# A change to a kernel

A Trainium2 kernel in Tile. Each change is traced through the code before it is run; then its result is given, and at the end why.

## The inputs

From the reference program:

~~~python
D_MODEL = 2048
BATCH = 1
SEQ = 256
DEPTH = 1
CHUNK = 64
MEM_LEN = 256
D_MIX = D_MODEL
D_POOL = D_MIX // 2
POOL_WINDOWS = (2, 4, 8, 16)
N_POOL_GROUPS = len(POOL_WINDOWS)
POOL_GROUP = D_POOL // N_POOL_GROUPS
D_GLA = D_MIX - D_POOL
GLA_HEADS = 4
GLA_DV = D_GLA // GLA_HEADS
GLA_DK = GLA_DV // 2
D_GLA_K = GLA_HEADS * GLA_DK
GLA_GATE_RANK = 16
GLA_GATE_TEMP = 16.0
XATTN_HEADS = 4
XATTN_HEAD_DIM = D_MODEL // XATTN_HEADS
D_FF = ((8 * D_MODEL // 3 + 255) // 256) * 256
RMS_EPS = 1e-6
IN_SPLITS = (D_POOL,
             D_POOL + D_GLA_K,
             D_POOL + 2 * D_GLA_K,
             D_POOL + 2 * D_GLA_K + D_GLA,
             D_POOL + 2 * D_GLA_K + 2 * D_GLA)
IN_COLS = D_POOL + 2 * D_GLA_K + 2 * D_GLA + GLA_GATE_RANK
kernel_name = "hymba_pool_gla_macaron_memxattn"
_drawn_inputs = setup_inputs
def setup_inputs(seed: int = 0) -> dict:
    key = jax.random.key(seed)
    ks = jax.random.split(key, 32)
    def dense(k, shape, fan_in):
        return jax.random.normal(k, shape, jnp.float32) * (fan_in ** -0.5)
    def gain(k, shape):
        return 1.0 + 0.02 * jax.random.normal(k, shape, jnp.float32)
    L = DEPTH
    return {
        "x": jax.random.normal(ks[0], (BATCH, SEQ, D_MODEL), jnp.float32),
        "mem": jax.random.normal(ks[1], (BATCH, MEM_LEN, D_MODEL), jnp.float32),
        "ffn1_norm": gain(ks[2], (L, D_MODEL)),
        "ffn1_w_gate": dense(ks[3], (L, D_MODEL, D_FF), D_MODEL),
        "ffn1_w_up": dense(ks[4], (L, D_MODEL, D_FF), D_MODEL),
        "ffn1_w_down": dense(ks[5], (L, D_FF, D_MODEL), D_FF),
        "mix_norm": gain(ks[6], (L, D_MODEL)),
        "w_in": dense(ks[7], (L, D_MODEL, IN_COLS), D_MODEL),
        "pool_w": dense(ks[8], (L, N_POOL_GROUPS, POOL_GROUP, POOL_GROUP), POOL_GROUP),
        "pool_scale": 1.0 + 0.1 * jax.random.normal(ks[9], (L, D_POOL), jnp.float32),
        "gla_w_a2": dense(ks[10], (L, GLA_GATE_RANK, D_GLA_K), GLA_GATE_RANK),
        "gla_b_a": 0.1 * jax.random.normal(ks[11], (L, D_GLA_K), jnp.float32),
        "gla_head_norm": gain(ks[12], (L, D_GLA)),
        "w_out": dense(ks[13], (L, D_MIX, D_MODEL), D_MIX),
        "xattn_norm": gain(ks[14], (L, D_MODEL)),
        "mem_norm": gain(ks[15], (L, D_MODEL)),
        "xattn_w_q": dense(ks[16], (L, D_MODEL, D_MODEL), D_MODEL),
        "xattn_w_kv": dense(ks[17], (L, D_MODEL, 2 * D_MODEL), D_MODEL),
        "xattn_w_o": dense(ks[18], (L, D_MODEL, D_MODEL), D_MODEL),
        "ffn2_norm": gain(ks[19], (L, D_MODEL)),
        "ffn2_w_gate": dense(ks[20], (L, D_MODEL, D_FF), D_MODEL),
        "ffn2_w_up": dense(ks[21], (L, D_MODEL, D_FF), D_MODEL),
        "ffn2_w_down": dense(ks[22], (L, D_FF, D_MODEL), D_FF),
        "final_norm": gain(ks[23], (D_MODEL,)),
    }
def setup_inputs(seed=0):
    import zlib
    import numpy as np
    out = dict(_drawn_inputs(seed))
    spreads = {}
    factors = {'ffn1_norm': 5.649,
     'mix_norm': 3.272,
     'gla_b_a': 3.692,
     'gla_head_norm': 8.0,
     'xattn_norm': 8.0,
     'mem_norm': 8.0,
     'ffn2_norm': 21.445,
     'final_norm': 8.263}
    for name, (base, spread) in spreads.items():
        noise = np.random.default_rng([zlib.crc32(name.encode()), seed]).standard_normal(out[name].shape)
        drawn = base * np.exp(spread * noise) if base else spread * noise
        out[name] = __import__('jax').numpy.asarray(drawn.astype(out[name].dtype))
    for name, factor in factors.items():
        out[name] = (out[name] * factor).astype(out[name].dtype)
    return out
~~~

## The kernel

This version passes the check below. Parts that the changes do not touch are left out, as marked.

~~~python
from contextlib import ExitStack
import concourse.bass as bass
import concourse.tile as tile
from concourse import mybir
from concourse.masks import make_identity
F32 = mybir.dt.float32
F32R = mybir.dt.float32r
AF = mybir.ActivationFunctionType
ALU = mybir.AluOpType
AX = mybir.AxisListType
PSUM = bass.MemoryType.PSUM
P = 128
D = 2048
S = 256
M = 256
FF = 5632
KT = D // P
NB = 512
CH = 64
H = 4
DK = 128
DV = 256
EPS = 1e-6
XHD = D // H
WINDOWS = (2, 4, 8, 16)
PAD = 16
G_FFN1, G_MIX, G_X, G_MEM, G_FFN2, G_PS, G_HN, G_BA, G_END = 0, 16, 32, 48, 64, 80, 88, 96, 100
class Stream:
    AHEAD = 2
    RAW = 3
    FIRST = 4
    def __init__(self):
        self.items = []
        self.units = []
        self.pending = []
    def _flush(self):
        due = [f for n, f in self.pending if n <= 0]
        self.pending = [(n, f) for n, f in self.pending if n > 0]
        self.items += [(None, f) for f in due]
    def op(self, f, after=0):
        self.pending.append((after, f))
        self._flush()
    def unit(self, load, f, split=None, prepare=None):
        self.items.append((len(self.units), f))
        self.units.append((load, split, prepare))
        self.pending = [(n - 1, h) for n, h in self.pending]
        self._flush()
    def emit(self, load, prepare, split):
        done, w, late = -1, {}, []
        for u, f in self.items:
            if u is None:
                f()
                continue
            ahead = min(u, 1) if u < self.FIRST else self.AHEAD
            while done < min(u + ahead, len(self.units) - 1):
                done += 1
                while late:
                    late.pop(0)()
                if done + 1 < len(self.units):
                    prepare(done + 1, self.units[done + 1][2])
                w[done], rest = split(done, self.units[done][1])
                def finish(done=done, rest=rest):
                    if rest:
                        rest()
                    if done + self.RAW < len(self.units):
                        load(done + self.RAW)
                if rest:
                    late.append(finish)
                else:
                    finish()
            f(*w.pop(u))
def build(ctx, tc, I, out):
    nc = tc.nc
    st = Stream()
    head = ctx.enter_context(tc.tile_pool(name="head", bufs=1))
    main = ctx.enter_context(tc.tile_pool(name="main", bufs=1))
    wpool = ctx.enter_context(tc.tile_pool(name="wpool", bufs=1))
    const = ctx.enter_context(tc.tile_pool(name="const", bufs=1))
    tmp = ctx.enter_context(tc.tile_pool(name="tmp", bufs=1))
    psum = ctx.enter_context(tc.tile_pool(name="psum", bufs=4, space=PSUM))
    scope = {"stack": None}
    def open_scope(name, shared=None):
        def f():
            scope["shared"] = shared or {}
            scope["stack"] = ExitStack()
            scope["pool"] = scope["stack"].enter_context(
                tc.tile_pool(name=name, bufs=1, reuse_waits="tile")
            )
        return f
    def close_scope():
        scope["stack"].close()
        scope["stack"] = None
    def ptile(name):
        return psum.tile([P, 2, NB], F32, tag="ps", name=name)
    def four(ps):
        return ps.rearrange("p a (b c) -> p (a b) c", c=S)
    cnt = [0]
    def uid(s):
        cnt[0] += 1
        return f"{s}{cnt[0]}"
    def ctile():
        return scope["pool"].tile([P, 2, S], F32, tag="c", name=uid("c"), bufs=2)
    def ttile():
        return scope["pool"].tile([P, 2, S], F32, tag="t", name=uid("t"), bufs=3)
    LINE = 32
    def whole_lines(pool, shape, dt, tag, name, bufs=1):
        n = 1
        for s in shape[1:]:
            n *= s
        t = pool.tile([shape[0], -(-n // LINE) * LINE], dt, tag=tag, name=name, bufs=bufs)[:, :n]
        if len(shape) == 3:
            t = t.rearrange("p (a b) -> p a b", b=shape[2])
        elif len(shape) == 4:
            t = t.rearrange("p (a b c) -> p a b c", b=shape[2], c=shape[3])
        return t
    def ctl(name, shape):
        return whole_lines(const, shape, F32, name, name)
    ident = head.tile([P, P], F32, tag="ident", name="ident")
    make_identity(nc, ident)
    ones = const.tile([P, P], F32, tag="ones", name="ones")
# ... lines 121 to 130 left out
    dram = ctx.enter_context(tc.tile_pool(name="dram", bufs=1, space=bass.MemoryType.DRAM))
    X = [dram.tile([S, 2 * NB], F32, tag=f"X{b}", name=f"X{b}") for b in range(2)]
    xs = main.tile([P, KT, 2, S], F32R, tag="xs", name="xs")
    ys = main.tile([P, KT, 2, S], F32R, tag="ys", name="ys")
    def gcol(i):
        return gains[:, i : i + 1]
    def bc(r, n=2):
        return r.unsqueeze(1).to_broadcast([P, n, r.shape[1]])
    def f32(ap):
        return ap.bitcast(F32)
    def spare_transposes(n):
        ps = ptile(uid("pwarm"))
        for _ in range(n):
            nc.tensor.transpose(ps[:, 0, :P], ident, ident)
    def rsqrt(dst, sums, n, w):
# ... lines 146 to 151 left out
        if w == 1:
            nc.vector.tensor_scalar(
                out=v, in0=v, scalar1=dst, scalar2=r, op0=ALU.mult, op1=ALU.add
            )
        else:
            nc.vector.tensor_tensor(out=v, in0=v, in1=dst, op=ALU.mult)
            nc.vector.tensor_tensor(out=v, in0=v, in1=r, op=ALU.add)
        return nc.vector.reciprocal(out=dst, in_=v)
    def diagonal(col):
        d = scope["pool"].tile([P, P], F32, tag="diag", name=uid("diag"), bufs=4)
        nc.vector.tensor_scalar_mul(d, ident, col)
        return d
    def spread(ps, t, d):
        nc.tensor.matmul(ps[:, t * P : (t + 1) * P], ones, d, start=True, stop=True)
    def split_scaled(dst, kt, src, scale):
        hi = nc.scalar.activation(dst[:, kt, 0, :], src, AF.Copy, scale=scale)
        lo = nc.vector.scalar_tensor_tensor(
            out=dst[:, kt, 1, :], in0=src, scalar=scale, in1=f32(dst[:, kt, 0, :]),
            op0=ALU.mult, op1=ALU.subtract,
        )
        return hi, lo
    latest = {}
    def in_turn(engine, f):
        if engine in latest:
            with tc.issue_after(latest[engine].ins):
                latest[engine] = f()
        else:
            latest[engine] = f()
    def behind_weights(f):
        with tc.issue_after(latest["vector"].ins), tc.issue_after(latest["scalar"].ins):
            return f()
    def among_weights(f):
        scalar, vector = behind_weights(f)
        latest["vector"] = vector
        if scalar is not None:
            latest["scalar"] = scalar
    def split_weights(hi, lo, src):
        in_turn("scalar", lambda: nc.scalar.copy(hi, src))
        in_turn("vector", lambda: nc.vector.tensor_tensor(
            out=lo, in0=src, in1=f32(hi), op=ALU.subtract
        ))
    def split(hi, lo, src):
        high = nc.scalar.copy(hi, src)
        return high, nc.vector.tensor_tensor(out=lo, in0=src, in1=f32(hi), op=ALU.subtract)
    def split_pair(dst, kt, src):
        split(dst[:, kt : kt + 2, 0, :], dst[:, kt : kt + 2, 1, :], src)
    def row_squares(src, c):
        for h in range(2):
            j = tmp.tile([P, S], mybir.dt.bfloat16, tag="q", name=uid("q"))
            nc.scalar.activation(j, src[h], AF.Square, accum_out=ss[:, h, c : c + 1])
    diag, rows = {}, {}
    def finish_norm(n, spread_too=True):
        nc.vector.tensor_reduce(out=sums, in_=ss[:, :, :n], axis=AX.X, op=ALU.add)
        done = rsqrt(Rcol, sums, D, 2)
        if spread_too:
            diag["R"] = [diagonal(Rcol[:, t : t + 1]) for t in range(2)]
        return done
    def spread_norm():
        ps = ptile(uid("ps"))
        for t in range(2):
            spread(ps[:, 0, :], t, diag["R"][t])
        R = rows["R"] = scope["pool"].tile([P, S], F32, tag="R", name=uid("R"))
        nc.vector.tensor_copy(R, ps[:, 0, :S])
    def joined(ps, dst, scale=None, first=False):
        c = ctile()
        nc.scalar.copy(c, ps[:, :, S:])
        add = nc.vector.tensor_tensor(out=dst, in0=ps[:, :, :S], in1=c, op=ALU.add)
        if first:
            latest["vector"] = add
        if scale is not None:
            nc.vector.tensor_tensor(out=dst, in0=dst, in1=bc(scale), op=ALU.mult)
    def block_a(srcs, act, evict, delays=(0, 1)):
        n_k = 4 * len(srcs)
        held = {}
        def unit(gi):
            def fn(wh, wl):
# ... lines 228 to 230 left out
                for kk in range(4):
# ... lines 232 to 234 left out
                    for n in range(4):
# ... lines 236 to 241 left out
                        for i, (o, w, x) in enumerate(parts):
                            nc.tensor.matmul(
                                o, w, x, start=k == 0 and i == 0, stop=last and i == 1
                            )
            return fn
# ... lines 247 to 250 left out
    def products(ps, act, k, h, wh, wl, first, last):
        tok = slice(h * P, (h + 1) * P)
        parts = [(act[:, k, 0, tok], wh), (act[:, k, 0, tok], wl), (act[:, k, 1, tok], wh)]
        for i, (a, w) in enumerate(parts):
            nc.tensor.matmul(ps, a, w, start=first and i == 0, stop=last and i == 2)
    def block_t(srcs, act, evict, delays=(0, 0), amid=None):
        n_k = 2 * len(srcs)
        held = {}
        def unit(gi):
            def fn(wh, wl):
                if gi == 0:
                    held["ps"] = [ptile(uid("pt")) for _ in range(2)]
                wh, wl = (w.rearrange("p (k j n) -> p k j n", j=2, n=NB) for w in (wh, wl))
                quarters = [(j, kk) for j in range(2) for kk in range(2)]
                if amid is not None and gi == 0:
                    quarters.sort(key=lambda q: q[1])
                for n, (j, kk) in enumerate(quarters):
                    if amid is not None and n == (1 if gi else 2):
                        amid(gi)
                    k = 2 * gi + kk
                    for h in range(2):
                        products(held["ps"][j][:, h, :], act, k, h, wh[:, kk, j], wl[:, kk, j],
                                 k == 0, k == n_k - 1)
            return fn
        for gi, src in enumerate(srcs):
            st.unit(src, unit(gi))
        for j in range(2):
            st.op(lambda j=j: evict(j, held["ps"][j]), delays[j])
    def jtile():
        return tmp.tile([P, NB], F32, tag="j", name=uid("j"))
    class Sums:
        def __init__(self, name, act, pairs, over):
            self.name, self.act, self.pairs, self.over = name, act, pairs, over
        def make(self, g):
            act, i = self.act, self.pairs.index(g)
            n = 3 if self.over else 4
            if i == 0:
                self.tile = scope["pool"].tile(
                    [P, len(self.pairs), 2, n, P], F32R, tag=self.name, name=uid(self.name)
                )
            a, k = jtile(), slice(2 * g, 2 * g + 2)
            nc.vector.tensor_tensor(
                out=a.rearrange("p (k s) -> p k s", k=2), in0=f32(act[:, k, 0, :]),
                in1=f32(act[:, k, 1, :]), op=ALU.add,
            )
            a = a.rearrange("p (n s) -> p n s", n=4)
            p11, p21, p12, p22 = (a[:, m] for m in range(4))
            nc.vector.tensor_tensor(out=p11, in0=p11, in1=p21, op=ALU.subtract)
            nc.vector.tensor_tensor(out=p21, in0=p22, in1=p21, op=ALU.subtract)
            nc.vector.scalar_tensor_tensor(
                out=p22, in0=p11, scalar=-1.0, in1=p22, op0=ALU.mult, op1=ALU.subtract
            )
            nc.vector.tensor_tensor(out=p12, in0=p12, in1=p22, op=ALU.add)
            done = split(self.tile[:, i, 0], self.tile[:, i, 1], a[:, 4 - n :])
            if self.over:
                done = split(act[:, 2 * g, 0, P:], act[:, 2 * g, 1, P:], p11)
            return done
        def parts(self, g):
            i, n = self.pairs.index(g), 3 if self.over else 4
            t = [[self.tile[:, i, p, m] for p in range(2)] for m in range(n)]
            return [[self.act[:, 2 * g, p, P:] for p in range(2)]] + t if self.over else t
    def seven_tile(tag, n, dt, u, bufs):
        name = f"{tag}{u}"
        tag, size, bufs = scope["shared"].get(tag, (tag, n, bufs))
        return scope["pool"].tile([P, size], dt, tag=tag, name=name, bufs=bufs)[:, :n]
    def add_weights(u, raw):
        t = seven_tile("T", 4 * NB, F32, u, 1)
        w = raw.rearrange("p (b n) -> p b n", n=NB)
        v = t.rearrange("p (b n) -> p b n", n=NB)
        for o, a, b in (
            (v[:, 0:2], w[:, 1:3], w[:, 0:1].to_broadcast([P, 2, NB])),
            (v[:, 2], v[:, 0], w[:, 2]),
            (v[:, 3], v[:, 2], w[:, 3]),
        ):
            in_turn("vector", lambda: nc.vector.tensor_tensor(out=o, in0=a, in1=b, op=ALU.add))
        return t
    def split_seven(u, raw, t):
        th, tl = (
            wpool.tile([P, 4 * NB], F32R, tag=n, name=f"{n}{u}", bufs=st.AHEAD + 1)
            for n in ("wh", "wl")
        )
        r = [seven_tile(n, 3 * NB, F32R, u, 2) for n in ("xh", "xl")]
        split_weights(*r, raw[:, NB:])
        split_weights(th, tl, t)
        parts = [x.rearrange("p (b n) -> p b n", n=NB) for x in (th, tl, *r)]
        return [parts], None
    def seven(banks, act, sums, g, fresh, ends, weights):
        th, tl, rh, rl = weights
        k0, k1, lo, hi = 2 * g, 2 * g + 1, slice(0, P), slice(P, S)
# ... lines 340 to 349 left out
        for n in order:
            (a, b), wh, wl = table[n]
            for j, (x, w) in enumerate(((a, wh), (a, wl), (b, wh))):
                nc.tensor.matmul(
                    banks[n], x, w, start=n in fresh and j == 0, stop=n in ends and j == 2
                )
    def block_s(srcs, act, sums, order, evict, merge=None, sevens=None):
        sevens = [g for g in order if g in (sevens or sums.pairs)]
        held, seen = {"banks": {}}, set()
        def banks(*names):
            t = ptile(uid("pt"))
            for i, n in enumerate(names):
                held["banks"][n] = t[:, i]
            return t
        def open_whole():
            if "ps" not in held:
                c = banks("P2", "P4")
                held["ps"] = (banks("P3", "P0"), c)
        def open_parts():
            held["parts"] = (banks("P1", "P6"), banks("P7", "P5"))
        names = {(1, 0): "P2", (1, 1): "P4", (0, 0): "P3", (0, 1): "P0"}
        def unit_s(g):
            def fn(weights):
                if g == sevens[0]:
                    open_parts()
                open_whole()
                fresh = {f"P{i}" for i in range(1, 8)} - seen
                seen.update(fresh)
                ends = ("P1", "P5", "P6", "P7") if g == sevens[-1] else ()
                seven(held["banks"], act, sums, g, fresh, ends, weights)
            return fn
        def unit_p(g):
            def fn(wh, wl):
                open_whole()
                wh, wl = (w.rearrange("p (k j n) -> p k j n", j=2, n=NB) for w in (wh, wl))
                for j in (1, 0):
                    for h in range(2):
                        n = names[j, h]
                        for kk in range(2):
                            products(held["banks"][n], act, 2 * g + kk, h, wh[:, kk, j],
                                     wl[:, kk, j], n not in seen and kk == 0,
                                     g == order[-1] and kk == 1)
                        seen.add(n)
            return fn
        def combine():
            e = held["e"] = scope["pool"].tile([P, 4, NB], F32, tag="sg", name=uid("sg"), bufs=2)
            a, b = held["parts"]
            nc.scalar.copy(e[:, 0], a[:, 0])
            nc.vector.tensor_tensor(out=e[:, 3], in0=a[:, 1], in1=e[:, 0], op=ALU.add)
            nc.vector.tensor_tensor(
                out=e[:, 1:3], in0=b, in1=e[:, 3:4].to_broadcast([P, 2, NB]), op=ALU.add
            )
            nc.vector.tensor_tensor(out=e[:, 3], in0=b[:, 1], in1=e[:, 1], op=ALU.add)
            if merge is not None:
                merge(e[:, 2:4], e[:, 0:2])
        def join(j):
            if merge is not None:
                evict(j, held["ps"][j])
                return
            e = held["e"][:, 0:2] if j else held["e"][:, 2:4]
            nc.vector.tensor_tensor(
                out=e, in0=held["ps"][j], in1=e, op=ALU.add if j else ALU.subtract
            )
            evict(j, e)
        for g in order:
            if g in sevens:
                st.unit(srcs[g], unit_s(g), split_seven, add_weights)
                if g == sevens[-1]:
                    st.op(combine)
            else:
                st.unit(srcs[g], unit_p(g))
        for j in (1, 0):
            st.op(lambda j=j: join(j))
    def block_b(srcs, act, evict, delay=0):
        n_k = 4 * len(srcs)
        held = {}
        def unit(gi):
            def fn(wh, wl):
                if gi == 0:
                    held["ps"] = ptile(uid("pb"))
                wh, wl = (w.rearrange("p (k n) -> p k n", n=NB) for w in (wh, wl))
                for kk in range(4):
                    k = 4 * gi + kk
                    for h in range(2):
                        products(held["ps"][:, h, :], act, k, h, wh[:, kk], wl[:, kk],
                                 k == 0, k == n_k - 1)
            return fn
        for gi, src in enumerate(srcs):
            st.unit(src, unit(gi))
        st.op(lambda: evict(held["ps"]), delay)
    def wload(dst, w, k0, n, n0, cols=NB):
        nc.sync.dma_start(
            dst, w[k0 * P : (k0 + n) * P, n0 : n0 + cols].rearrange("(k p) n -> p k n", p=P)
        )
    def wblock(w, n0, k0=0, nk=KT):
        def src(k):
            return lambda raw: wload(raw.rearrange("p (k n) -> p k n", n=NB), w, k, 4, n0)
        return [src(k0 + k) for k in range(0, nk, 4)]
    loaded = []
    def wwide(w, n0, k0=0, nk=KT):
        def src(k):
            def load(raw):
                raw = raw.rearrange("p (k n) -> p k n", n=2 * NB)
                if len(loaded) < 3:
                    for kk in range(2):
                        parts = (0, NB) if not loaded else (0,)
                        for c in parts:
                            n = 2 * NB // len(parts)
                            wload(raw[:, kk : kk + 1, c : c + n], w, k + kk, 1, n0 + c, n)
                else:
                    wload(raw, w, k, 2, n0, 2 * NB)
                next(first_loads, None)
                loaded.append(1)
            return load
        return [src(k0 + k) for k in range(0, nk, 2)]
    def wtwo(wa, wb, n0, k0=0, nk=KT):
        def src(k):
            def load(raw):
                raw = raw.rearrange("p (k j n) -> p k j n", j=2, n=NB)
                for j, w in enumerate((wa, wb)):
                    wload(raw[:, :, j, :], w, k, 2, n0)
            return load
        return [src(k0 + k) for k in range(0, nk, 2)]
    def gain_columns(names, queue):
        t = rows["gain"] = scope["pool"].tile([P, P], F32, tag="gain", name=uid("gain"), bufs=2)
        if len(names) > 1:
            behind_weights(lambda: nc.vector.memset(t, 0.0))
        for name, at, n in names:
            queue.dma_start(t[at : at + n, :], I[name].rearrange("o (k p) -> (o k) p", p=P))
    def turn_gains(lo, hi):
        ps = ptile(uid("pgain"))
        n = hi if lo == 0 else P
        nc.tensor.transpose(ps[:, 0, :n], rows["gain"][:n, :], ident[:n, :n])
        copied = nc.vector.tensor_copy(gains[:, lo:hi], ps[:, 0, lo:hi])
        if lo == 0:
            latest["vector"] = copied
    xrows = {}
    def x_tile(b):
        xrows[b] = scope["pool"].tile([P, 2, 2 * NB], F32, tag="sg", name=uid("x"), bufs=2)
        return xrows[b]
    def load_x(c):
        b = c // 4
        if c % 4 == 0:
            x_tile(b)
        at = (c % 4) * S
        nc.sync.dma_start(
            xrows[b][:, :, at : at + S],
            I["x"][0].rearrange("(h p) d -> p h d", p=P)[:, :, c * S : (c + 1) * S],
        )
    def first_load_order():
        for c in range(1, 8):
            load_x(c)
            yield
    first_loads = first_load_order()
    def x_cols(c, n):
        b = c // (2 * NB)
        return xrows[b][:, :, c - b * 2 * NB : c - b * 2 * NB + n]
    def x_chunk(c):
        v = ptile(uid("px"))[:, 0, :].rearrange("p (a b) -> p a b", a=2)
        k = 2 * c
        for j in range(2):
            for h in range(2):
                nc.tensor.transpose(
                    v[:, j, h * P : (h + 1) * P], x_cols((k + j) * P, P)[:, h], ident
                )
        for j in range(2):
            rows["parts", c, j] = split_scaled(xs, k + j, v[:, j, :], gcol(G_FFN1 + k + j))
        if c:
            latest["scalar"], latest["vector"] = rows["parts", c, 1]
    def amid_first(u):
        for c in ((1,), (2,), (3, 4))[u] if u < 3 else (u + 2,):
            if c < 8:
                x_chunk(c)
    def x_squares(c):
        with tc.issue_after(rows["parts", c, 1][0].ins):
            row_squares([x_cols(c * S, S)[:, h] for h in range(2)], c)
    def more_gains():
        gain_columns(
            [("mix_norm", G_MIX, 16), ("xattn_norm", G_X, 16), ("mem_norm", G_MEM, 16),
             ("ffn2_norm", G_FFN2, 16), ("pool_scale", G_PS, 8), ("gla_head_norm", G_HN, 8),
             ("gla_b_a", G_BA, 4)], nc.sync,
        )
    def fetch_x(b, src=None):
        t = x_tile(b)
        for h in range(2):
            rows_h = slice(h * P, (h + 1) * P)
            nc.sync.dma_start(
                t[:, h], X[b][rows_h, :] if src is None else src[rows_h, b * 2 * NB : (b + 1) * 2 * NB]
            )
    def store_x(b):
        for h in range(2):
            nc.sync.dma_start(X[b][h * P : (h + 1) * P, :], xrows[b][:, h])
    def residual(scale, b, last=1):
        def evict(j, ps):
            x = x_cols((2 * b + j) * NB, NB)
            nc.vector.scalar_tensor_tensor(
                out=x, in0=ps, scalar=scale, in1=x, op0=ALU.mult, op1=ALU.add
            )
            if j == last:
                store_x(b)
        return evict
    def early_parts(scale, b):
        def merge(minus, plus):
            for j, e, s in ((1, plus, scale), (0, minus, -scale)):
                x = x_cols((2 * b + j) * NB, NB)
                nc.vector.scalar_tensor_tensor(
                    out=x, in0=e, scalar=s, in1=x, op0=ALU.mult, op1=ALU.add
                )
        return merge
    def fold(c, gain):
        v = four(ptile(uid("px")))
        x = x_cols(c * NB, NB)
        for j in range(4):
            for h in range(2):
                nc.tensor.transpose(
                    v[:, j, h * P : (h + 1) * P], x[:, h, j * P : (j + 1) * P], ident
                )
        def parts():
            for j in range(4):
                done = split_scaled(xs, 4 * c + j, v[:, j, :], gcol(gain + 4 * c + j))
            return done
        among_weights(parts)
        for h in range(2):
            q = tmp.tile([P, NB], F32, tag="j", name=uid("j"))
            nc.scalar.activation(q, x[:, h], AF.Square, accum_out=ss[:, h, c : c + 1])
    Y_PAIRS, Y_ORDER, Y_SEVEN = (0, 4), ((1, 2, 3, 4, 0, 5, 6, 7), (1, 2, 0, 3, 4, 5, 6, 7)), ((0,), (0, 4))
    y_sums = Sums("ye", ys, Y_PAIRS, True)
    def make_y_sums(first=2):
        for g, after in zip(Y_PAIRS, (first, 4)):
            st.op(lambda g=g: among_weights(lambda: y_sums.make(g)), after)
    def into_x(w, act, scale, gain=None, k0=0, nk=KT, spread_too=True, src=None,
               sums=None):
        for b in range(2):
            st.op(lambda b=b: fetch_x(b, src), 2)
            cols = wwide(w, b * 2 * NB, k0, nk)
            if sums is None:
                block_t(cols, act, residual(scale, b))
            else:
                block_s(cols, act, sums, Y_ORDER[b], residual(scale, b, 0), early_parts(scale, b),
                        Y_SEVEN[b])
            if gain is not None:
                for j in range(2):
                    st.op(lambda c=2 * b + j: fold(c, gain), 1)
        if gain is not None:
            st.op(lambda: finish_norm(4, spread_too), 2)
            if spread_too:
                st.op(spread_norm, 3)
    FF_PARTS = ((0, 4), (4, 4), (8, 3))
    PAIRS = (0, 2, 4)
    CLEAR = PAIRS[-1] + 2
    def ffn(wg, wu, wd, down, amid=None):
        gate = {}
        x_sums = Sums("xe", xs, PAIRS, False)
        def hidden():
            e = scope["pool"].tile([P, 4, NB], F32, tag="sg", name=uid("sg"), bufs=2)
            return {0: e[:, 2:4], 1: e[:, 0:2]}
        def ev_gate(j, c, fresh):
            if fresh and fresh == 1 + j:
                gate["new"] = hidden()
            g = gate["new"][j] if fresh else c
            gate[j] = g
            for h in range(2):
                nc.scalar.activation(g[:, h, :], c[:, h, :], AF.Silu, scale=Rcol[:, h : h + 1])
        def late_up(held, j, c):
            behind_weights(lambda: ev_up(j, c, held))
        def ev_up(j, c, held=gate):
            g = held[j]
            for h in range(2):
                nc.vector.scalar_tensor_tensor(
                    out=g[:, h, :], in0=c[:, h, :], scalar=Rcol[:, h : h + 1], in1=g[:, h, :],
                    op0=ALU.mult, op1=ALU.mult,
                )
        def turn(g, k):
            v = four(ptile(uid("ph")))
            for i in range(4):
                for h in range(2):
                    nc.tensor.transpose(
                        v[:, i, h * P : (h + 1) * P], g[:, h, i * P : (i + 1) * P], ident
                    )
            split(ys[:, k : k + 4, 0, :], ys[:, k : k + 4, 1, :], v)
        for i, g in enumerate(PAIRS):
            st.op(lambda g=g: among_weights(lambda: x_sums.make(g)), (5, 7, 8)[i])
        for lo, n in FF_PARTS:
            whole = n == KT // 4
            for b in range(0, n - 1, 2):
                n0 = (lo + b) * NB
                if lo == b == 0:
                    block_t(wwide(wg, n0), xs, lambda j, ps: ev_gate(j, ps, 1), amid=amid)
                else:
                    block_s(wwide(wg, n0), xs, x_sums, range(8), lambda j, c: ev_gate(j, c, 0))
                held, up = {}, {}
                into_down = whole and b
                block_s(wwide(wu, n0), xs, x_sums, range(8), up.__setitem__)
                st.op(lambda held=held: held.update(gate))
                for j in (1, 0):
                    st.op(lambda j=j, held=held, up=up: late_up(held, j, up[j]),
                          0 if into_down else 3)
                wait = 1 if into_down else CLEAR
                for j in range(2):
                    st.op(lambda j=j, b=b, held=held: turn(held[j], 4 * (b + j)), wait)
            if n % 2:
                def both(j, c):
                    if j:
                        ev_gate(1, c, 0)
                        gate[0] = gate[1]
                    else:
                        ev_up(0, c)
                block_s(wtwo(wu, wg, (lo + n - 1) * NB), xs, x_sums, range(8), both)
                st.op(lambda n=n: turn(gate[0], 4 * (n - 1)), 1)
            if whole:
                make_y_sums()
            down(wd, 4 * lo, 4 * n, lo + n == FF // NB, y_sums if whole else None)
    st.op(lambda: spare_transposes(12))
    st.op(lambda: turn_gains(0, G_MIX))
    st.op(lambda: x_chunk(0))
    st.op(lambda: spare_transposes(4))
    for c in range(8):
        st.op(lambda c=c: x_squares(c), min(c + 1, 6))
    def first_factor():
        nc.scalar.activation(chain[:, 1, 0:2], invc[:, 0:2], AF.Sqrt)
        done = finish_norm(8, False)
        return nc.scalar.activation(sums, Rcol, AF.Silu), done
    st.op(lambda: among_weights(first_factor), 6)
    st.op(more_gains, 14)
    st.op(lambda: turn_gains(G_MIX, G_END), 22)
    def down_first(wd, k0, nk, last, sums):
        into_x(wd, ys, 0.5, G_MIX if last else None, k0, nk, src=None if k0 else I["x"][0],
               sums=sums)
    ffn(I["ffn1_w_gate"][0], I["ffn1_w_up"][0], I["ffn1_w_down"][0], down_first,
        amid_first)
    st.op(close_scope, 1)
    st.op(open_scope("s_mix"), 1)
    w_in = I["w_in"][0]
    mix = {}
    def mt(name, shape, tag=None, bufs=1):
        t = whole_lines(scope["pool"], shape, F32, tag or name, uid(name), bufs)
        mix[name] = t
        return t
    def mixer_constants():
        keep = mt("keep", [P, S])
        nc.gpsimd.memset(keep, 1.0)
        for c in range(S // CH):
            nc.gpsimd.memset(keep[:, c * CH : c * CH + 1], 0.0)
        wa2 = mt("wa2", [32, H * DK])
        for i in range(2):
            nc.sync.dma_start(wa2[16 * i : 16 * i + 16, :], I["gla_w_a2"][0])
    st.op(mixer_constants, 2)
    def m4():
        return scope["pool"].tile([P, 2 * 2 * (S + PAD)], F32, tag="m4", name=uid("m4"), bufs=3)
    def as_pad(t):
        return t[:, : 2 * (S + PAD)].rearrange("p (a b) -> p a b", a=2)
    def as_four(t):
        return t[:, : 4 * S].rearrange("p (a b) -> p a b", a=4)
    def ev_pool(b):
        def evict(p, ps):
# ... lines 705 to 707 left out
            L = S + PAD
# ... lines 709 to 711 left out
            while n < w:
                lo = 2 * n - 1
                nc.vector.tensor_tensor(
                    out=dst[:, :, lo:L], in0=src[:, :, lo:L], in1=src[:, :, lo - n : L - n], op=ALU.add
                )
                src, dst, other, n = dst, other, dst, 2 * n
# ... lines 718 to 727 left out
    def load_pool(raw):
        nc.sync.dma_start(
            raw.rearrange("p (g t d) -> p g t d", g=4, t=2),
            I["pool_w"][0].rearrange("g (t p) d -> p g t d", p=P),
        )
# ... lines 733 to 746 left out
    def pool_out(g):
        for dt in range(2):
            split_scaled(ys, 2 * g + dt, mix["pp", g][:, dt, :], gcol(G_PS + 2 * g + dt))
    def load_a(raw):
        nc.sync.dma_start(
            raw[:, : KT * 16].rearrange("p (k c) -> p k c", c=16),
            w_in[:, 8 * NB :].rearrange("(k p) c -> p k c", p=P),
        )
    def split_a(w, raw):
        src = raw[:, : KT * 16].rearrange("p (k c) -> p k c", c=16)
        v = w.rearrange("p (k c) -> p k c", c=P)
        nc.vector.tensor_scalar_mul(v, bc(ident, KT), 0.0)
        split(v[:, :, 0:16], v[:, :, 16:32], src)
    def a_unit(w):
        ps = mix["pa"] = ptile(uid("pa"))
        w = w.rearrange("p (k c) -> p k c", c=P)
        for k in range(KT):
            nc.tensor.matmul(
                ps[:, 0, :], w[:, k, :], xs[:, k].rearrange("p a b -> p (a b)"),
                start=k == 0, stop=k == KT - 1,
            )
    def ev_a():
        ps = mix["pa"]
        c = ctile()
        t = mt("aT", [32, S])
        nc.scalar.copy(c[:32, 0, :], ps[:32, 0, S:])
        nc.vector.tensor_tensor(out=t, in0=ps[:32, 0, :S], in1=c[:32, 0, :], op=ALU.add)
        nc.vector.tensor_tensor(out=t, in0=t, in1=rows["R"][:32, :], op=ALU.mult)
    def decay():
        v = four(ptile(uid("pz")))
        for h in range(H):
            nc.tensor.matmul(
                v[:, h, :], mix["wa2"][:, h * DK : (h + 1) * DK], mix["aT"], start=True, stop=True
            )
        z, e, cum = (as_four(m4()) for _ in range(3))
# ... lines 782 to 795 left out
        E = mt("E", [P, 4 * 4])
# ... lines 797 to 806 left out
        F = mt("F", [P, 3, 4])
# ... lines 808 to 810 left out
    def ev_q(p, ps):
        if p == 0:
            mt("q", [P, H, S])
        q = mix["q"][:, 2 * p : 2 * p + 2, :]
        joined(ps, q)
        nc.vector.scalar_tensor_tensor(
            out=q, in0=q, scalar=DK ** -0.5, in1=bc(rows["R"]), op0=ALU.mult, op1=ALU.mult
        )
    def ev_k(p, ps):
        if p == 0:
            mt("k", [P, H, S])
        k = mix["k"][:, 2 * p : 2 * p + 2, :]
        joined(ps, k)
        nc.vector.tensor_tensor(out=k, in0=k, in1=mix["e"][:, 2 * p : 2 * p + 2, :], op=ALU.mult)
    block_a(wblock(w_in, 0), xs, ev_pool(0))
    block_a(wblock(w_in, NB), xs, ev_pool(1))
    st.unit(load_a, a_unit, split_a)
    st.op(ev_a)
    st.op(decay, 2)
    block_a(wblock(w_in, 2 * NB), xs, ev_q)
    block_a(wblock(w_in, 3 * NB), xs, ev_k)
    st.unit(load_pool, pool_unit)
    for g in range(4):
        st.op(lambda g=g: pool_out(g))
    def ev_v(b):
        def evict(ps):
            if b == 0:
                mt("v", [P, 2, 2 * NB])
                s = mt("ST", [P, 2, S])
                nc.gpsimd.memset(s[64:128, 0, 0:CH], 0.0)
                nc.gpsimd.memset(s[64:128, 1, 2 * CH : 3 * CH], 0.0)
            for h in range(2):
                nc.scalar.activation(
                    mix["v"][:, h, b * NB : (b + 1) * NB], ps[:, h, :], AF.Copy, scale=Rcol[:, h : h + 1]
                )
        return evict
    def scores(h):
# ... lines 848 to 850 left out
        QD = m4()
        at = (0, 3 * CH, 5 * CH)
# ... lines 853 to 861 left out
        for j in range(4):
            part = slice((j % 2) * CH, (j % 2 + 1) * CH)
            rhs = QD[:, at[j] + j * CH : at[j] + S] if j < 3 else q[:, 3 * CH :]
            nc.tensor.matmul(
                ps[part, j // 2, j * CH : S], kd[:, j * CH : (j + 1) * CH], rhs, start=True, stop=True
            )
        s = mix["ST"]
# ... lines 869 to 871 left out
    def attend(h):
        s, v = mix["ST"], mix["v"]
        po = ptile(uid("po"))
        for vt in range(2):
            col = h * DV + vt * P
            nc.tensor.matmul(
                po[:, vt, :S], v[:, 0, col : col + P], s[:, 0, :], start=True, stop=False
            )
            nc.tensor.matmul(
                po[:, vt, 2 * CH : S], v[:, 1, col : col + P], s[:, 1, 2 * CH :], start=False, stop=True
            )
        if h % 2 == 0:
# ... lines 884 to 888 left out
    def head_squares(h):
        sq = mix["osq", h]
        nc.vector.tensor_tensor(out=sq[:, 0, :], in0=sq[:, 0, :], in1=sq[:, 1, :], op=ALU.add)
    def head_norms(b):
        pn = ptile(uid("pn"))
        for i in range(2):
            sq = mix["osq", 2 * b + i]
            for t in range(2):
                nc.tensor.matmul(
                    pn[:, 0, 2 * i + t : 2 * i + t + 1], sq[:, 0, t * P : (t + 1) * P],
                    ones[:, 0:1], start=True, stop=True,
                )
        r = mt("r", [P, 4])
        rsqrt(r, pn[:, 0, :4], DV, 4)
        mix["diag"] = [diagonal(r[:, i : i + 1]) for i in range(4)]
    def head_scale(b):
        ps = ptile(uid("ps"))
        for i in range(4):
            spread(ps[:, i // 2, :], i % 2, mix["diag"][i])
        for i in range(2):
            oz = mix["oz", b][:, 2 * i : 2 * i + 2, :]
            nc.vector.tensor_tensor(out=oz, in0=oz, in1=bc(ps[:, i, :S]), op=ALU.mult)
    def ev_g(b):
        def evict(p, ps):
            h = 2 * b + p
            t = ttile()
            joined(ps, t, rows["R"], b == 0)
            nc.scalar.activation(t, t, AF.Silu)
            for vt in range(2):
                nc.vector.scalar_tensor_tensor(
                    out=t[:, vt, :], in0=mix["oz", b][:, 2 * p + vt, :], scalar=gcol(G_HN + 2 * h + vt),
                    in1=t[:, vt, :], op0=ALU.mult, op1=ALU.mult,
                )
            split_pair(ys, 8 + 2 * h, t)
# ... lines 923 to 931 left out
        st.op(lambda b=b: head_norms(b), 5 - 2 * b)
        st.op(lambda b=b: head_scale(b), 6 - b)
# ... lines 934 to 938 left out
    def xt(name, shape, dt=F32, tag=None, bufs=1):
        t = whole_lines(scope["pool"], shape, dt, tag or name, uid(name), bufs)
        xa[name] = t
        return t
    def mem_in():
        for h in range(2):
            t = xt(f"mem{h}", [P, D], tag="kv", bufs=2)
            nc.sync.dma_start(t, I["mem"][0, h * P : (h + 1) * P, :])
    def mem_squares(lo, hi):
        for c in range(lo, hi):
            row_squares([xa[f"mem{h}"][:, c * S : (c + 1) * S] for h in range(2)], c)
    def mem_norm():
        nc.vector.tensor_reduce(out=sums, in_=ss, axis=AX.X, op=ALU.add)
        rsqrt(Rm, sums, D, 2)
        for h in range(2):
            nc.vector.tensor_scalar_mul(xa[f"mem{h}"], xa[f"mem{h}"], Rm[:, h : h + 1])
    def mem_fold(c):
        v = four(ptile(uid("tm")))
        for j in range(4):
            for h in range(2):
                nc.tensor.transpose(
                    v[:, j, h * P : (h + 1) * P],
                    xa[f"mem{h}"][:, c * NB + j * P : c * NB + (j + 1) * P], ident,
                )
        for j in range(4):
            split_scaled(xs, 4 * c + j, v[:, j, :], gcol(G_MEM + 4 * c + j))
# ... lines 965 to 968 left out
        st.op(lambda c=c: behind_weights(lambda: mem_squares(2 * c, 2 * c + 2)), c + 3)
    st.op(lambda: behind_weights(mem_norm), 7)
    w_q, w_kv, w_o = I["xattn_w_q"][0], I["xattn_w_kv"][0], I["xattn_w_o"][0]
    def ev_Q(h):
        def evict(p, ps):
            t = ttile()
            joined(ps, t, rows["R"])
            split_pair(ys, 4 * h + 2 * p, t)
        return evict
    def ev_K(p, ps):
        if p == 0:
            xt("K", [P, 4, 2, M], F32R, tag="kv", bufs=2)
        t = ttile()
        joined(ps, t)
        split_pair(xa["K"], 2 * p, t)
    def ev_V(ps):
        V = xt("V", [P, 2, 2, XHD], F32R, tag="kv", bufs=2)
        split(V[:, :, 0, :], V[:, :, 1, :], ps)
# ... lines 987 to 1009 left out
    def probs(h):
        ps = ptile(uid("pt"))
        for mtile in range(2):
            for t in range(2):
                nc.tensor.transpose(
                    ps[:, mtile, t * P : (t + 1) * P], xa["P"][:, t, mtile * P : (mtile + 1) * P], ident
                )
        PT = xt("PT", [P, 2, 2, S], F32R)
        split(PT[:, :, 0, :], PT[:, :, 1, :], ps[:, :, :S])
    def values(h):
        for p in range(2):
            ps = ptile(uid("pv"))
            for d in range(2):
                col = slice((2 * p + d) * P, (2 * p + d + 1) * P)
                parts = [(m, a, b) for m in range(2) for a, b in ((0, 0), (0, 1), (1, 0))]
                for i, (m, a, b) in enumerate(parts):
                    nc.tensor.matmul(
                        ps[:, d, :S], xa["V"][:, m, a, col], xa["PT"][:, m, b, :],
                        start=i == 0, stop=i == 5,
                    )
            split_pair(ys, 4 * h + 2 * p, ps[:, :, :S])
# ... lines 1031 to 1037 left out
        st.op(lambda h=h: logits(h), 2)
        st.op(lambda h=h: probs(h), 3)
        block_b(wblock(w_kv, D + h * NB), xs, ev_V)
        st.op(lambda h=h: values(h), 1)
# ... lines 1042 to 1046 left out
    def last_gain():
        fin["gB"] = scope["pool"].tile([P, D], F32, tag="T", name="gB")
        nc.sync.dma_start(fin["gB"], I["final_norm"].partition_broadcast(P))
    def down_last(wd, k0, nk, last, sums):
        if last:
            down_end(wd, k0, nk)
        else:
            into_x(wd, ys, 0.5, None, k0, nk, sums=sums)
    def down_end(wd, k0, nk):
# ... lines 1056 to 1069 left out
        def unit(b, k):
            def fn(wh, wl):
                for h in range(2):
                    mm(b, k, h, wh, wl)
            return fn
        def end_unit(b):
            def fn(wh, wl):
                kept.append((wh, wl))
                mm(b, nk - 2, 0, wh, wl)
            return fn
        def update(nb, h):
            if h == 0:
                t = scope["pool"].tile([P, 3 * NB], F32, tag=("xh", "xl")[nb % 2], name=uid("O"), bufs=2)
                fin[nb] = t[:, : 2 * NB].rearrange("p (h n) -> p h n", h=2)
            xn = x_cols(nb * NB, NB)[:, h]
            return nc.vector.scalar_tensor_tensor(
                out=xn, in0=acc_ps[nb][:, h, :], scalar=0.5, in1=xn, op0=ALU.mult, op1=ALU.add
            )
        def square(nb, h):
            return nc.scalar.activation(
                fin[nb][:, h], x_cols(nb * NB, NB)[:, h], AF.Square, accum_out=ss[:, h, nb : nb + 1]
            )
        def weigh(nb, h):
            nc.gpsimd.tensor_tensor(
                out=fin[nb][:, h], in0=x_cols(nb * NB, NB)[:, h],
                in1=fin["gB"][:, nb * NB : (nb + 1) * NB], op=ALU.mult,
            )
        def in_order(ins):
            return tc.keep_in_program_order(ins)
        def row_factor(h, between=None):
# ... lines 1100 to 1112 left out
            in_order(nc.vector.reciprocal(out=r, in_=v))
        def finish(engine, h, c, lo=0, hi=NB, queue=nc.sync):
            at = slice(c * NB + lo, c * NB + hi)
            x, r = fin[c][:, h, lo:hi], Rcol[:, h : h + 1]
            o = x_cols(c * NB, NB)[:, h, lo:hi]
            if engine is nc.scalar:
                in_order(nc.scalar.activation(o, x, AF.Copy, scale=r))
            elif h == 1 and c >= 2:
                in_order(nc.vector.scalar_tensor_tensor(
                    out=o, in0=o, scalar=r, in1=fin["gB"][:, at], op0=ALU.mult, op1=ALU.mult
                ))
            else:
                in_order(nc.vector.tensor_scalar_mul(o, x, r))
            queue.dma_start(out[0, h * P : (h + 1) * P, at], o)
# ... lines 1127 to 1151 left out
        def ready_sqrt():
            tc.keep_in_program_order(nc.scalar.activation(sums, Rcol, AF.Sqrt))
# ... lines 1154 to 1165 left out
    raws, summed = {}, {}
    def prepare(u, f):
        if f:
            summed[u] = f(u, raws[u])
    def load(u):
        raws[u] = wpool.tile([P, 4 * NB], F32, tag="raw", name=f"raw{u}", bufs=st.RAW)
        st.units[u][0](raws[u])
    def split_unit(u, own):
        raw = raws.pop(u)
        if own is split_seven:
            return split_seven(u, raw, summed.pop(u))
        parts = [
            wpool.tile([P, 4 * NB], F32R, tag=t, name=f"{t}{u}", bufs=st.AHEAD + 1)
# ... lines 1179 to 1183 left out
        hi, lo = parts
# ... lines 1185 to 1197 left out
_INS = ['x', 'mem', 'ffn1_norm', 'ffn1_w_gate', 'ffn1_w_up', 'ffn1_w_down', 'mix_norm', 'w_in',
# ... lines 1199 to 1201 left out
_OUT = (1, S, D)
def program(shapes):
    import concourse.bacc as _bacc
    nc = _bacc.Bacc("TRN2", target_bir_lowering=False, num_devices=1)
    args = {
        name: nc.dram_tensor(f"in_{name}", shapes[name], F32, kind="ExternalInput").ap()
        for name in _INS
    }
    out = nc.dram_tensor("out", _OUT, F32, kind="ExternalOutput").ap()
    with tile.TileContext(nc, schedule_with_timeline_sim=True) as tc, ExitStack() as ctx:
        build(ctx, tc, args, out)
    return nc
def kernel(**inputs):
    import numpy as _np
    from concourse.bass_utils import run_bass_kernel_spmd as _run
    arrays = {f"in_{name}": _np.ascontiguousarray(inputs[name]) for name in _INS}
    nc = program({name: arrays[f"in_{name}"].shape for name in _INS})
    r = _run(nc, [arrays], core_ids=[0])
    return r.results[0]["out"]
~~~

## The check

Each version is built for the chip and then run in the instruction-level simulator with its race detector on. The run must end, and the outputs must be finite and agree with the reference within bounds. A version can fail by a data race, a semaphore race, a deadlock, NaN or inf, wrong values, a read of memory that it has not written, or a refusal by the build. The simulator fills memory that was never written with NaN and refuses most reads of bytes that still belong to an earlier tile. Tile gives a tile its slot at its first write; tiles of one tag take their slots in the order in which the code first writes them, while other ready work may be reordered; a deadlock over slots is found when the kernel is built.

## Change 1, to the kernel above

~~~diff
--- before.py
+++ after.py
@@ -56,9 +56,13 @@
                 done += 1
                 while late:
                     late.pop(0)()
-                if done + 1 < len(self.units):
-                    prepare(done + 1, self.units[done + 1][2])
+                after = self.units[done + 1][2] if done + 1 < len(self.units) else None
+                both = after and self.units[done][2]
+                if not both:
+                    prepare(done + 1, after)
                 w[done], rest = split(done, self.units[done][1])
+                if both:
+                    prepare(done + 1, after)
                 def finish(done=done, rest=rest):
                     if rest:
                         rest()
@@ -595,11 +599,11 @@
             if spread_too:
                 st.op(spread_norm, 3)
     FF_PARTS = ((0, 4), (4, 4), (8, 3))
-    PAIRS = (0, 2, 4)
-    CLEAR = PAIRS[-1] + 2
+    PAIRS, ORDER = (0, 2, 4, 6), (0, 1, 2, 3, 4, 6, 5, 7)
+    CLEAR = 7
     def ffn(wg, wu, wd, down, amid=None):
         gate = {}
-        x_sums = Sums("xe", xs, PAIRS, False)
+        x_sums = Sums("xe", xs, PAIRS, True)
         def hidden():
             e = scope["pool"].tile([P, 4, NB], F32, tag="sg", name=uid("sg"), bufs=2)
             return {0: e[:, 2:4], 1: e[:, 0:2]}
@@ -628,7 +632,7 @@
                     )
             split(ys[:, k : k + 4, 0, :], ys[:, k : k + 4, 1, :], v)
         for i, g in enumerate(PAIRS):
-            st.op(lambda g=g: among_weights(lambda: x_sums.make(g)), (5, 7, 8)[i])
+            st.op(lambda g=g: among_weights(lambda: x_sums.make(g)), (5, 7, 9, 10)[i])
         for lo, n in FF_PARTS:
             whole = n == KT // 4
             for b in range(0, n - 1, 2):
@@ -636,10 +640,10 @@
                 if lo == b == 0:
                     block_t(wwide(wg, n0), xs, lambda j, ps: ev_gate(j, ps, 1), amid=amid)
                 else:
-                    block_s(wwide(wg, n0), xs, x_sums, range(8), lambda j, c: ev_gate(j, c, 0))
+                    block_s(wwide(wg, n0), xs, x_sums, ORDER, lambda j, c: ev_gate(j, c, 0))
                 held, up = {}, {}
                 into_down = whole and b
-                block_s(wwide(wu, n0), xs, x_sums, range(8), up.__setitem__)
+                block_s(wwide(wu, n0), xs, x_sums, ORDER, up.__setitem__)
                 st.op(lambda held=held: held.update(gate))
                 for j in (1, 0):
                     st.op(lambda j=j, held=held, up=up: late_up(held, j, up[j]),
@@ -654,7 +658,7 @@
                         gate[0] = gate[1]
                     else:
                         ev_up(0, c)
-                block_s(wtwo(wu, wg, (lo + n - 1) * NB), xs, x_sums, range(8), both)
+                block_s(wtwo(wu, wg, (lo + n - 1) * NB), xs, x_sums, ORDER, both)
                 st.op(lambda n=n: turn(gate[0], 4 * (n - 1)), 1)
             if whole:
                 make_y_sums()
~~~

### Trace

1. Hunks, in the order of the diff.
- `emit`: the next unit's `prepare` moves behind the current `split` when both are seven-product units. Touches `raws`, `summed`, tag `T`.
- `PAIRS` gains 6, `ORDER` is new, and `CLEAR` goes from 6 to 7. Touches PSUM tag `ps`, tag `sg`, and the turn time.
- `x_sums` becomes `over=True`: tag `xe`, plus writes into `xs[:, 2g, :, P:]`.
- The delays of the makes become (5, 7, 9, 10).
- Three `block_s` calls take `ORDER`.

2. Size of `xe`. Before: 3 pairs x 2 x 4 x 128 x 4 B = 12,288 B. After: 4 x 2 x 3 x 128 x 4 B = 12,288 B. There is no growth.

3. Does `emit` still prepare every unit once? If `units[done][2]` or `after` is None, the call stays ahead of `split`, and `prepare` does nothing for a None function, even for an index past the end. If both are set, `split(done)` pops `summed[done]`, which was made one trip earlier, and then `prepare(done + 1)` reads `raws[done + 1]`. Loads run three ahead, through `load(done + self.RAW)` in `finish`, so that tile was loaded two trips before. `raws.pop` removes only the current unit.

4. Why does the order matter? `T` has one buffer. `ORDER` puts g=4 and g=6 at positions 4 and 5. In the trip done=4 the split reads T(4) through `split_weights(th, tl, t)`, and only then does `add_weights` write T(5). T(4) can be released by instructions already traced. With the former order T(5) would have been requested before T(4)'s reader. Positions 0, 2 and 4 are not adjacent, and position 7, ahead of the next block's 0, is plain. The slot question closes on `if both:`.

5. Tags `xh`/`xl`, two buffers. Split(4) comes before f(2): units 2 and 4 are live, two slots. Split(5) comes before f(3): f(2) has been traced, so 4 and 5 are live, two slots. Split(8) comes before f(6): both are consumed. `wh`/`wl` keep one tile per unit with three buffers, as for any sequence of units.

6. Overwriting `xs`: who reads chunk 2g, tokens 128 to 255, in plain form after its make? Units 0 to 7 are `block_t`, and unit gi reads k = 2gi and 2gi+1. make(0) follows unit 4, make(2) unit 6, make(4) unit 8 and make(6) unit 9. The plain reads of these pairs are in units 0, 2, 4 and 6, all earlier, and Tile orders the write after them. Later blocks pass `sevens=None`, so every g in `PAIRS` goes through `unit_s`. The plain units are 1, 3, 5 and 7, and they read their own chunks.

7. Are the sums ready? The up block is units 8 to 15 with g = 0, 1, 2, 3, 4, 6, 5, 7. Pair 4 is used at unit 12 and pair 6 at unit 13, after makes at 9 and 10 units. The sources: `amid_first` writes chunks 1; 2; 3 and 4; 5; 6; 7 in units 0 to 5, so chunk 6 exists at unit 4. In the second FFN the last `fold` has delay 1, also before.

8. Does `parts` give the same list? Without over, the tile holds a[:, 0:4]. With over it holds a[:, 1:4], and p11 is written by `split(act[:, 2 * g, 0, P:], act[:, 2 * g, 1, P:], p11)`; `parts` puts that one first. Both forms list p11, p21, p12, p22. `make` reads `act` into `a` before it overwrites. The table of `seven` is left out; `y_sums` is an over instance handled through the same function and interface. The new destinations are F32R SBUF slices written by ScalarE and VectorE, which is legal. At the end of FFN1 `fold` rewrites all of `xs`.

9. Accumulation flags. P1 to P7 start at g=0 through `fresh`. P0 starts at g=1, kk=0. P1, P5, P6 and P7 stop at g=6 (`sevens[-1]`). P0, P2, P3 and P4 stop at g=7, which is `order[-1]` and plain. Each name owns a bank, so no start clears another group's bits; the Trainium skill's PSUM page makes that clearing per bank x quadrant.

10. PSUM slots. `ps` has four slots of two banks. A block holds all four from position 0 to `combine`, now after position 5. The turns have delay `CLEAR` = 7, so they come after position 6, when two slots are free. Into the down block the wait is 1, but there the seven unit opens its parts only at position 4 (order 1, 2, 3, 4, 0), so two slots are free.

11. Other `ptile` calls with fixed delays: `turn_gains(G_MIX, G_END)` at 22. Units 0-7, 8-15 and 16-23 are the first gate, the up and the second gate block. The 22nd unit is unit 21, position 5, now g=6, the last seven unit. `unit` flushes pending operations before `st.op(combine)` is called, so the transpose into `pgain` is traced before `combine`, with all four slots held. Before, `combine` came one unit earlier. Is this a deadlock?

12. Follow the dependencies. `pgain` waits for a parts tile's release. That release waits for `combine`: `nc.scalar.copy(e[:, 0], a[:, 0])` and VectorE adds. `combine` needs unit 21's matmuls, traced before, and an `sg` slot. It opens no `ps` tile, reads neither `gains` nor `pgain`, and has no `issue_after` edge. First writes within one tag keep code order; ready work on other engines may pass. So `combine` can be scheduled, freeing the slots, and the transpose then follows on TensorE. No ring of waits forms. `turn_gains` with lo=16 leaves `latest` unchanged, so no weight chain hangs on it either.

13. Does `combine` get its `sg` slot there? Gate tile A is live until its turn at 7. Up tile B is last read by `late_up` at delay 3. The new tile comes at 6 and takes B's slot. In the next block A has been freed by the turn at 7. In the odd block the new tile likewise takes the up tile's slot at 6, and the turn at 7 comes before the joins at 8.

14. `gB` also takes tag `T`; the place where `last_gain` is queued is left out. `down_end` is called after the odd block is queued, but this cannot be settled from the printed lines.

15. Weighing. The values, the slots and the flags hold. The riskiest new access is the overwrite of `xs[:, 2g, :, P:]`, closed by `sevens = [g for g in order if g in (sevens or sums.pairs)]` and by the makes coming after units 0, 2, 4 and 6. The riskiest order is `pgain` ahead of `combine`, which closes because `combine` depends on nothing behind it. The forecast is a pass, with some doubt left on that slot order.

Verdict before the run: it passes the check (chance of passing: 83 in 100).

### Result

The version passed the check.

## Why change 1 passed

A near version deadlocked:

~~~text
DeadlockException: Deadlock detected!
Tile raw15_672 (needed by I-673, InstDMACopy from kernel.py::441) is waiting for a slot of tag 'raw' of pool 'wpool' (bufs=3); all of that tag's slots are held by raw12_540, raw13_579, raw14_624.
Tile T13_660 (needed by I-661, InstTensorTensor from kernel.py::325) is waiting for a slot of tag 'T' of pool 's_ffn1' (bufs=1); all of that tag's slots are held by T12_616.
If the tiles on a line above must be live at the same time, raise bufs= for their tag or give some of them another tag.
  line 1218, in kernel: nc = program({name: arrays[f"in_{name}"].shape for name in _INS})
[cut]
~~~

From that version to this one:

~~~diff
--- before.py
+++ after.py
@@ -57,7 +57,11 @@
                 while late:
                     late.pop(0)()
-                if done + 1 < len(self.units):
-                    prepare(done + 1, self.units[done + 1][2])
+                after = self.units[done + 1][2] if done + 1 < len(self.units) else None
+                both = after and self.units[done][2]
+                if not both:
+                    prepare(done + 1, after)
                 w[done], rest = split(done, self.units[done][1])
+                if both:
+                    prepare(done + 1, after)
                 def finish(done=done, rest=rest):
                     if rest:
~~~

The tightest place is tag `T`, which has one buffer, now that `ORDER` puts pairs 4 and 6 side by side as units 12 and 13 of the first up block. `add_weights` writes T13. The last readers of T12 are in `split_weights(th, tl, t)` of unit 12.

In the near version `prepare(done + 1, ...)` ran ahead of `split(done, ...)`. T13's first write (I-661) then needed the slot held by T12_616. `in_turn("vector", ...)` had already chained unit 12's subtractions behind T13's adds, so T12 could never be released. The message names the slot, its holder and I-661. The `issue_after` edge is read from the code. The raw15_672 line follows: raw12_540 is still waiting for unit 12's split.

In this version `if both:` moves the call behind the split. T12's readers are then traced and chained first, and T13's adds follow them. The deciding rule comes from the code and the message: with one buffer, the old tile's last reader must not be ordered behind the new tile's first write.

The kernel before the change kept the old call order. It was protected by its orders: no two seven-product units were neighbours. They stood at positions 0, 2 and 4 in the gate and up blocks, at position 4 alone in the first down block (`Y_SEVEN` makes pair 4 plain there), and at positions 2 and 4 in the second. Every one of these blocks ended on plain pair 7.

On a chip. No chip run of this version is shown, and a pass in the simulator leaves that open.

The trace in hindsight. The forecast was right. Step 4 decided it: it named the single `T` buffer, the adjacent positions 4 and 5 and the former order's fault, closing on `if both:`. It did not mention the `in_turn` chain, which closes the near version's ring.

One number is false. Step 4 says "In the trip done=4"; in `emit` unit 4 belongs to the first `block_t` and is plain, and the first such trip is done=12, with T12 and T13. Step 5 uses the same numbers: its units 2, 4, 5 and 8 are positions counted from a block's start, not values of `done`, and its slot counts hold when read that way.

The other counts hold: 12,288 B both ways, makes after units 4, 6, 8 and 9, and `turn_gains` after unit 21, ahead of `combine`.

The pass settles for the build the doubts of steps 11 to 14, including `gB` in tag `T`, which rested on left-out lines. The table of `seven` in step 8 was also left out.

To carry over. When a reordering makes two users of a one-buffer tag adjacent, check that the first tile's last reader is traced, and chained by any issue-order edge, before the second tile's first write.
